# A change to a kernel

A Trainium2 kernel in raw Bass. Each change is traced through the code before it is run; then its result is given, and at the end why.

## The inputs

From the reference program:

~~~python
D_MODEL = 1024
BATCH = 1
SEQ = 256
DEPTH = 2
DEC_BATCH = 8
DEC_SEQ = 1
PAST_LEN = 2048
PAGE_SIZE = 128
D_MIX = 2 * D_MODEL
ML_WIDTH = 3 * D_MIX // 8
ML_HEADS = 6
ML_DH = ML_WIDTH // ML_HEADS
SSD_WIDTH = 3 * D_MIX // 8
SSD_HEADDIM = 64
SSD_HEADS = SSD_WIDTH // SSD_HEADDIM
SSD_STATE = 128
SSD_GROUPS = 2
SSD_CONV_DIM = SSD_WIDTH + 2 * SSD_GROUPS * SSD_STATE
CONV_W = 4
RET_WIDTH = D_MIX // 4
RET_HEADS = 4
RET_DH = RET_WIDTH // RET_HEADS
ROPE_BASE = 10000.0
CHUNK = 128
MEM_LEN = 256
CA_HEADS = 4
CA_DH = D_MODEL // CA_HEADS
D_FF = 11 * D_MODEL // 4
N_EXPERTS = 8
TOP_K = 2
D_EXPERT = D_FF // 2
N_DENSE = (DEPTH + 1) // 2
N_MOE = DEPTH // 2
D_IN_PROJ = 4 * ML_WIDTH + 2 * ML_HEADS + SSD_WIDTH + SSD_CONV_DIM + SSD_HEADS + 4 * RET_WIDTH
EPS = 1e-6
kernel_name = 'hybrid_mlstm_ssd_retention_decoder_step'
~~~

The reference program's inputs, by name, type and shape:

~~~text
x_prompt: float32 [1, 256, 1024]
x_sample: float32 [8, 1, 1024]
state_mlstm_c: float32 [2, 8, 6, 128, 128]
state_mlstm_n: float32 [2, 8, 6, 128]
state_mlstm_m: float32 [2, 8, 6]
state_ssd_conv: float32 [2, 8, 3, 1280]
state_ssd: float32 [2, 8, 12, 64, 128]
state_ret: float32 [2, 8, 4, 128, 128]
cache_mem_k: float32 [2, 8, 256, 4, 256]
cache_mem_v: float32 [2, 8, 256, 4, 256]
mem_prompt: float32 [1, 256, 1024]
norm_mix: float32 [2, 1024]
w_in: float32 [2, 1024, 7192]
ml_i_bias: float32 [2, 6]
ml_f_bias: float32 [2, 6]
ml_norm: float32 [2, 768]
ssd_conv_w: float32 [2, 4, 1280]
ssd_conv_b: float32 [2, 1280]
ssd_dt_bias: float32 [2, 12]
ssd_a_log: float32 [2, 12]
ssd_d: float32 [2, 12]
ssd_norm: float32 [2, 768]
ret_norm: float32 [2, 512]
w_out: float32 [2, 2048, 1024]
norm_ca: float32 [2, 1024]
norm_mem: float32 [2, 1024]
w_ca_q: float32 [2, 1024, 1024]
w_ca_k: float32 [2, 1024, 1024]
w_ca_v: float32 [2, 1024, 1024]
w_ca_o: float32 [2, 1024, 1024]
norm_ffn: float32 [2, 1024]
ffn_w_gate: float32 [1, 1024, 2816]
ffn_w_up: float32 [1, 1024, 2816]
ffn_w_down: float32 [1, 2816, 1024]
moe_w_router: float32 [1, 1024, 8]
moe_w_gate: float32 [1, 8, 1024, 1408]
moe_w_up: float32 [1, 8, 1024, 1408]
moe_w_down: float32 [1, 8, 1408, 1024]
norm_final: float32 [1024]
~~~

## The kernel

This version passes the check below. Parts that the changes do not touch are left out, as marked.

~~~python
from contextlib import ExitStack
import numpy as np
import concourse.bass as bass
from concourse import mybir
F32 = mybir.dt.float32
F32R = mybir.dt.float32r
ALU = mybir.AluOpType
ACT = mybir.ActivationFunctionType
AX = mybir.AxisListType
P = 128
D_MODEL, SEQ, DEPTH, NB = 1024, 256, 2, 8
PAST_LEN = 2048
KT = D_MODEL // P
NT = SEQ + NB
NH, SH, RH = 6, 12, 4
SP = SH // 2
# ... lines 17 to 19 left out
CONV_T = 10
EPS = 1e-6
MASKED = -30000.0
Q_ML, K_ML, V_ML, O_ML, Z, XBC, Q_R, K_R, V_R, G_R, N_PROJ = 0, 6, 12, 18, 24, 30, 40, 44, 48, 52, 56
B_T, C_T = 6, 8
# ... lines 25 to 35 left out
G_MIX, G_CA, G_MEM, G_FFN, G_ML, G_SSD, G_RET, CONV_B, CONV_K, D_SKIP = 0, 8, 16, 24, 32, 38, 44, 48, 58, 98
N_PAR = 104
C_ID, C_MASK, C_ONES, C_ROT, C_COS, C_SIN = 0, 128, 256, 384, 512, 776
C_RET, C_TIE, C_SEL2, C_EPS, N_CONST = 1040, 1040 + 4 * 384, 1040 + 4 * 384 + 64, 2640 + 768, 2640 + 768 + 2
UNITS = NH + SP + RH
STATE_SLOTS = 3
class Steps:
    def __init__(self, eng, sem):
        self.eng, self.sem, self.n, self.i, self.per = eng, sem, 0, None, 0
    def __call__(self, ins):
        self.n += 1
        ins.then_inc(self.sem, 1)
        self.eng.wait_ge(self.sem, self.n if self.i is None else self.i * self.per + self.n)
# ... lines 49 to 55 left out
        self.used, self.at, self.piece, self.i, self.half = [0] * SLOTS, 0, 0, None, 0
    def block(self):
        if self.at in EMPTY_PLACES:
            self.at += PAIR_EMPTY
        s = self.at % SLOTS
        self.at, self.used[s] = self.at + 1, self.used[s] + 1
# ... lines 62 to 71 left out
        self.half, self.piece = 1 - self.half, self.piece + 1
# ... lines 73 to 85 left out
def rounds(eng, r, l, expert, st=None, steps=0):
# ... lines 87 to 100 left out
def program(nc, t):
    with ExitStack() as ctx:
        def sb(name, cols, rows=P, dt=F32):
            return ctx.enter_context(nc.sbuf_tensor(name, [rows, cols], dt))
        def view(name, cols, dt, offset):
            return nc.alloc_sbuf_tensor_at(name, [P, cols], dt, offset=offset)
        def sem(name):
            return ctx.enter_context(nc.semaphore(name))
# ... lines 109 to 111 left out
        proj, projR = (view(n_, N_PROJ * NT, dt, base + 4 * KT * NT) for n_, dt in (("proj", F32), ("projR", F32R)))
# ... lines 113 to 116 left out
        conv = sb("conv", CONV_T * NT)
        tmp = sb("tmp", KT * NT)
        stream = sb("stream", STATE_SLOTS * 1024)
# ... lines 120 to 138 left out
        gbc = sb("gbc", 192)
        nnew = sb("nnew", 48)
        rden = sb("rden", 48)
        npr = sb("npr", NH)
        vA = sb("vA", 48)
        xds = sb("xds", 48)
        yT = sb("yT", NB)
# ... lines 146 to 148 left out
        ps = ctx.enter_context(nc.psum_tensor("ps", [P, 8 * 512], F32))
        dma_const, dma_small, dma_out = sem("dma_const"), sem("dma_small"), sem("dma_out")
        landed = [sem(f"landed{s}") for s in range(SLOTS)]
        hi_ready, lo_ready = sem("hi_ready"), sem("lo_ready")
        piece_done = sem("piece_done")
        state_in = [sem(f"state_in{s}") for s in range(STATE_SLOTS)]
        state_out = [sem(f"state_out{s}") for s in range(STATE_SLOTS)]
        mem_in = sem("mem_in")
        act_step, dve_step = sem("act_step"), sem("dve_step")
        gate_sum, lin_free = sem("gate_sum"), [sem("lin_free0"), sem("lin_free1")]
        sq_ready, ss_ready, rs_ready, h_full, h_high, h_ready, x_ready = (sem(n) for n in (
            "sq_ready", "ss_ready", "rs_ready", "h_full", "h_high", "h_ready", "x_ready"))
        gate_abs, gate_exp, gate_one, gate_log = (sem(n) for n in ("gate_abs", "gate_exp", "gate_one", "gate_log"))
        gate_rows, gate_cols, gate_cols_in, gate_sexp, gate_bc, gate_bc_in = (sem(n) for n in (
            "gate_rows", "gate_cols", "gate_cols_in", "gate_sexp", "gate_bc", "gate_bc_in"))
        k_scaled, gates_done, conv_acc, conv_done = (sem(n) for n in ("k_scaled", "gates_done", "conv_acc", "conv_done"))
        rot_ready, rot_used, rot_done = sem("rot_ready"), sem("rot_used"), sem("rot_done")
        nq_ready, nden_ready, nden_done = sem("nq_ready"), sem("nden_ready"), sem("nden_done")
        ml_scores, ml_w, ml_weighted, ml_num, ml_h, ml_state = (sem(n) for n in (
            "ml_scores", "ml_w", "ml_weighted", "ml_num", "ml_h", "ml_state"))
        ssd_cb, ssd_dt, ssd_xdt, ssd_L, ssd_w, ssd_S, ssd_y, ssd_h, ssd_state = (sem(n) for n in (
# ... lines 170 to 176 stand in the diff
        o_high, o_low = sem("o_high"), sem("o_low")
        ca_scores, ca_max, ca_exp, ca_p, ca_pt, ca_ptc, ca_o, ca_oc = (sem(n) for n in (
            "ca_scores", "ca_max", "ca_exp", "ca_p", "ca_pt", "ca_ptc", "ca_o", "ca_oc"))
        cs_k, cs_scores, cs_sc, cs_turn, cs_max, cs_exp, cs_p, cs_back, cs_backc, cs_v, cs_oc = (sem(n) for n in (
            "cs_k", "cs_scores", "cs_sc", "cs_turn", "cs_max", "cs_exp", "cs_p", "cs_back", "cs_backc", "cs_v", "cs_oc"))
        rt_logits, rt_max, rt_exp, rt_comb, rt_turn, rt_combT = (sem(n) for n in (
            "rt_logits", "rt_max", "rt_exp", "rt_comb", "rt_turn", "rt_combT"))
        ex_mask, ex_bc, gu_silu, gu_full, gu_high, gu_low, down_free = (sem(n) for n in (
            "ex_mask", "ex_bc", "gu_silu", "gu_full", "gu_high", "gu_low", "down_free"))
        y_out = sem("y_out")
        def bank(b, lo=0, n=512, rows=P, r0=0):
            return ps[r0:r0 + rows, b * 512 + lo:b * 512 + lo + n]
        def tile(buf, i, lo=0, n=NT, rows=P):
            return buf[0:rows, i * NT + lo:i * NT + lo + n]
        def tiles3(buf, i, n, lo=0, w=NT):
            return buf[:, i * NT:(i + n) * NT].rearrange("p (k t) -> p k t", k=n)[:, :, lo:lo + w]
        def c(at, n=P, rows=P):
            return const[0:rows, at:at + n]
        def pcol(l, at):
            return par[:, l * N_PAR + at:l * N_PAR + at + 1]
        def slot(s, lo=0, n=BLOCK):
# ... lines 198 to 203 stand in the diff
            s, landed_before, half, q, buf = r.next_piece()
            act.wait_ge(landed[s], landed_before * 16 + 16)
            if r.i is not None or q >= BUFS:
                act.wait_ge(piece_done, q + (1 - BUFS))
            act.activation(wH[:, buf * PIECE:(buf + 1) * PIECE], slot(s, half * PIECE, PIECE), ACT.Copy).then_inc(hi_ready, 1)
        def split_low(dve, r):
            s, _, half, q, buf = r.next_piece()
            dve.wait_ge(hi_ready, q + 1)
            dve.tensor_tensor(wL[:, buf * PIECE:(buf + 1) * PIECE], slot(s, half * PIECE, PIECE),
                              f32(wH[:, buf * PIECE:(buf + 1) * PIECE]), ALU.subtract).then_inc(lo_ready, 1)
        ident, ones = c(C_ID), c(C_ONES)
        mW, mS, mVK, mKW, mEM, mDN = (hT[:, a:b] for a, b in (
            (0, 384), (384, 768), (768, 1280), (1280, 1536), (1536, 1792), (1792, 2048)))
# ... lines 217 to 223 stand in the diff
        sig, full = [tile(tmp, i) for i in range(2)], [tile(tmp, 2 + i) for i in range(2)]
        lg = conv[:, 0:24]
        lin_of, piece_of, n, q = {}, {}, 0, 0
        for name, k, pieces in (("in", 56, 1), ("gates", 1, 0), ("out", KT, 2), ("memk", KT, 1), ("memv", KT, 1), ("q", KT, 1), ("o", KT, 1)):
            lin_of[name], piece_of[name] = n, q
            n, q = n + k, q + k * pieces
# ... lines 230 to 234 left out
        def _(sp):
# ... lines 236 to 251 left out
            for dst, name in ((const, "const"), (xT, "x"), (par, "par"), (wgate, "wgate")):
                sp.dma_start(dst[:, :], t[name]).then_inc(dma_const, 16)
            for dst, name in ((hpar, "hpar"), (nst, "nst"), (cst, "cst"), (m0, "m0"), (alog, "alog"), (wrt, "wrt")):
                sp.dma_start(dst[:, :], t[name]).then_inc(dma_small, 16)
# ... lines 256 to 307 left out
            sp.dma_start(t["y"], tmp[:, :]).then_inc(y_out, 16)
            sp.wait_ge(y_out, 16)
            sp.wait_ge(dma_out, 16 * DEPTH * OUTS)
            for s in range(STATE_SLOTS):
                sp.wait_ge(state_out[s], 16 * DEPTH * len([u for u in range(UNITS) if u % STATE_SLOTS == s]))
# ... lines 313 to 315 left out
        def _(pe):
            r = Ring()
            def lin_bank(n):
                if n >= 2:
                    pe.wait_ge(lin_free[n % 2], n // 2)
# ... lines 321 to 326 left out
            def product(dst, high, low, kts=KT, k0=0, k_all=KT):
                _, _, _, q, buf = r.next_piece()
# ... lines 329 to 351 left out
            for l in range(DEPTH):
                L0 = l * LIN
# ... lines 354 to 365 left out
                with pe.Fori(peel, IN_ITERS) as i:
                    r.i = i - peel if peel else i
                    for j in range(per):
                        n = n0 + j
                        pe.wait_ge(lin_free[n % 2], i * (per // 2) + n // 2)
# ... lines 371 to 379 left out
                for j in range(2 * RH):
# ... lines 381 to 383 left out
                    pe.matmul(bank(4 + n % 2, 0, NT), c(C_ROT), tile(proj, Q_R + j), start=True, stop=True).then_inc(rot_ready, 1)
                pe.wait_ge(gate_rows, l + 1)
                for j in range(3):
                    pe.transpose(bank(2, 6 * j, 6), grow[:, j * P:(j + 1) * P], ident[0:6, 0:6])
                for j in range(3):
                    ins = pe.transpose(bank(2, 18 + 12 * j, 12), arow[:, j * P:(j + 1) * P], ident[0:12, 0:12])
                ins.then_inc(gate_cols, 1)
                pe.wait_ge(gate_sexp, l + 1)
                for h in range(NH):
                    pe.matmul(bank(3, 24 * h, 24), ident[0:6, h:h + 1].to_broadcast([6, P]), smR[:, :], start=True, stop=True)
                for j in range(SP):
                    ins = pe.matmul(bank(3, 144 + 8 * j, 8), const[0:12, C_SEL2 + j * P:C_SEL2 + (j + 1) * P], small[:, 8:16],
                                    start=True, stop=True)
# ... lines 397 to 402 stand in the diff
                pe.wait_ge(rot_used, (l + 1) * 2 * RH)
                pe.wait_ge(nden_done, l + 1)
                def turn_vk(b, v, k):
                    for st in range(2):
                        pe.transpose(bank(b, st * P, P), tile(proj, v, st * P, P), ident)
                    for st in range(2):
                        ins = pe.transpose(bank(b, SEQ + st * P, P), tile(proj, k, st * P, P), ident)
# ... lines 410 to 413 left out
                def ml_a(h):
# ... lines 415 to 418 left out
                    scores(2, K_ML + h, Q_ML + h)
                    causal(bank(3, 0, 384), h, 6, negM)
                    pe.matmul(bank(4, 0, SEQ), ident[0:6, h:h + 1].to_broadcast([6, P]), negm[:, :], start=True, stop=True)
                    turn_vk(5, V_ML + h, K_ML + h).then_inc(ml_scores, 1)
                def ml_d(h):
                    n = l * NH + h
                    pe.wait_ge(ml_weighted, n + 1)
                    if h:
                        pe.wait_ge(ml_h, n)
                        pe.wait_ge(ml_state, n)
                    blocks3(bank(6, 0, SEQ), lambda st: mVK[:, st * P:(st + 1) * P], mS)
                    blocks3(bank(6, SEQ, SEQ), lambda st: ones, mS)
                    for st in range(2):
                        pe.matmul(bank(7, 0, P), mVK[:, st * P:(st + 1) * P], mKW[:, st * P:(st + 1) * P], start=st == 0, stop=st == 1)
                    for st in range(2):
                        ins = pe.matmul(bank(7, P, 1), mKW[:, st * P:(st + 1) * P], ones[:, 0:1], start=st == 0, stop=st == 1)
# ... lines 435 to 441 stand in the diff
                for j in range(SP):
                    n, g = l * SP + j, j // 3
                    if j:
                        pe.wait_ge(ssd_h, n)
                        pe.wait_ge(ssd_state, n)
                    if j % 3 == 0:
                        bT, cT = tile(conv, B_T + g), tile(conv, C_T + g)
                        pe.matmul(bank(2, 0, SEQ), bT[:, 0:P], cT[:, 0:SEQ], start=True, stop=True)
                        pe.matmul(bank(2, SEQ, P), bT[:, P:SEQ], cT[:, P:SEQ], start=True, stop=True)
                        for st in range(2):
                            ins = pe.transpose(bank(3, st * P, P), bT[:, st * P:(st + 1) * P], ident)
                        ins.then_inc(ssd_cb, 1)
                    pe.matmul(bank(4, 0, NT), const[0:12, C_SEL2 + j * P:C_SEL2 + (j + 1) * P], spx[:, NT:2 * NT],
                              start=True, stop=True).then_inc(ssd_dt, 1)
                    for hh in range(2):
                        causal(bank(6 + hh, 0, 384), 2 * j + hh, 12, cum_a)
                    pe.wait_ge(ssd_xdt, n + 1)
# ... lines 459 to 464 stand in the diff
                        blocks3(dst, lambda st: sXT[:, st * P + 64 * hh:st * P + 64 * hh + 64], sS[:, hh * 384:(hh + 1) * 384])
# ... lines 466 to 471 stand in the diff
                for h in range(RH):
                    n = l * RH + h
                    if h:
# ... lines 475 to 506 stand in the diff
                    for g in range(n_banks):
                        for j in range(per):
                            ins = pe.matmul(bank(2 + g, 0, NT), ones, tile(hT, g * per + j), start=j == 0, stop=j == per - 1)
                    ins.then_inc(post_ss, 1)
                pe.wait_ge(post_low, 3 * (l + 1))
                lows = [Q_ML + h for h in range(NH)] + [Z + j for j in range(SP)] + [Q_R + h for h in range(RH)]
                highs = [Y_HI[0] + h for h in range(NH)] + [Y_HI[1] + j for j in range(SP)] + [Y_HI[2] + h for h in range(RH)]
# ... lines 514 to 518 left out
                for n in (L0 + lin_of["memv"] + 6, L0 + lin_of["memv"] + 7):
                    pe.wait_ge(lin_free[n % 2], n // 2 + 1)
# ... lines 521 to 527 left out
                for n in (L0 + lin_of["q"] + 6, L0 + lin_of["q"] + 7):
                    pe.wait_ge(lin_free[n % 2], n // 2 + 1)
# ... lines 530 to 596 left out
                for n in (L0 + LIN - 2, L0 + LIN - 1):
                    pe.wait_ge(lin_free[n % 2], n // 2 + 1)
                def expert(i, ee):
                    def at(per, n):
                        return n if i is None else i * (2 * per) + n
                    gu0, dn0 = l * 2 * F_TILES + ee * F_TILES, l * 2 * KT + ee * KT
                    for f in range(F_TILES):
                        if f >= 2:
                            pe.wait_ge(gu_full, at(F_TILES, gu0 + f - 1))
                        for g in range(2):
                            product(bank(2 * g + f % 2, 0, NT), h_high_part, h_low_part)
                        if moe and f == 0:
                            pe.wait_ge(ex_mask, at(1, ee + 1))
                            pe.matmul(bank(6, 0, NT), ones[0:NE, :], combM, start=True, stop=True).then_inc(ex_bc, 1)
                    for j in range(KT):
                        if j >= 2:
                            pe.wait_ge(down_free, at(KT, dn0 + j - 1))
                        dst = bank(4 + j % 2, 0, NT)
                        if j == 0:
                            pe.wait_ge(gu_low, at(F_TILES, gu0 + F_TILES))
# ... lines 617 to 621 left out
        def _(act):
# ... lines 623 to 628 left out
            def norm(k, src, sq, w=NT, s0=0, q0=0):
                act.activation(tiles3(sq, q0, KT, 0, w), tiles3(src, s0, KT, 0, w), ACT.Square).then_inc(sq_ready, 1)
# ... lines 631 to 633 left out
            def high(k):
                for j in range(KT):
                    act.wait_ge(h_full, k * KT + j + 1)
                    act.activation(tile(hH, j), tile(tmp, j), ACT.Copy).then_inc(h_high, 1)
            def take(n, q, dst, src, ahead=True):
# ... lines 639 to 641 left out
                act.activation(dst, src, ACT.Copy).then_inc(lin_free[n % 2], 1)
            for _ in range(AHEAD):
                split_high(act, r)
            for l in range(DEPTH):
                L0 = l * LIN
# ... lines 647 to 655 left out
                with act.Fori(peel, IN_ITERS) as i:
                    r.i = i - peel if peel else i
                    for j in range(2 * SLOTS):
# ... lines 659 to 661 left out
                        act.activation(proj[:, bass.ds(i * (2 * SLOTS * NT) + j * NT, NT)], bank(n % 2, 0, NT), ACT.Copy).then_inc(lin_free[n % 2], 1)
                r.end(IN_ITERS - peel)
                act.wait_ge(lin_free[(L0 + 55) % 2], (L0 + 55) // 2 + 1)
                act.wait_ge(lin_free[(L0 + 54) % 2], (L0 + 54) // 2 + 1)
                act.activation(proj[:, K_ML * NT:V_ML * NT], proj[:, K_ML * NT:V_ML * NT], ACT.Copy, scale=P ** -0.5)
                act.activation(proj[:, K_R * NT:V_R * NT], proj[:, K_R * NT:V_R * NT], ACT.Copy, scale=P ** -0.5).then_inc(k_scaled, 1)
# ... lines 668 to 679 left out
                act.activation(conv[:, :], conv[:, :], ACT.Silu).then_inc(conv_done, 1)
                act.wait_ge(gate_cols_in, l + 1)
                for h in range(NH):
# ... lines 683 to 692 left out
                    act.activation(npr[:, h:h + 1], bank(7, P, 1), ACT.Copy).then_inc(ml_state, 1)
                for j in range(SP):
# ... lines 695 to 700 left out
                    for hh in range(2):
                        for q, (lo, hi) in enumerate(((0, P), (P, SEQ), (SEQ, 384))):
                            col = 18 + 12 * q + 2 * j + hh
# ... lines 704 to 706 left out
                    act.activation(tile(proj, V_ML + j, 0, P), bank(5, SEQ, P), ACT.Copy).then_inc(ssd_state, 1)
                for h in range(RH):
# ... lines 709 to 713 left out
                    act.activation(tile(proj, K_R + h, 0, P), bank(7, 0, P), ACT.Copy).then_inc(ret_h, 1)
                act.wait_ge(dec_y, (l + 1) * UNITS)
                for k, (y0, nt, n_banks, width) in enumerate(((Q_ML, NH, NH, P), (Z, SP, 2, 3 * P), (Q_R, RH, RH, P))):
# ... lines 717 to 723 left out
                    act.activation(tmp[:, 0:n_banks * NT], tmp[:, 0:n_banks * NT], ACT.Exp, scale=-0.5).then_inc(post_rs, 1)
# ... lines 725 to 733 left out
                act.activation(tiles3(projR, CA_MEMH, KT, 0, MEM), tiles3(proj, CA_MEMN, KT, 0, MEM), ACT.Copy).then_inc(mem_high, 1)
# ... lines 735 to 749 left out
                for h in range(CAH):
# ... lines 751 to 759 left out
                    act.activation(tiles3(proj, CA_O + 2 * h, 2, 0, SEQ), bank(4).rearrange("p (a t) -> p a t", a=2), ACT.Copy).then_inc(ca_oc, 1)
# ... lines 761 to 769 left out
                act.activation(tiles3(proj, CA_O, KT, SEQ, NB), bank(5, 128, 64).rearrange("p (a t) -> p a t", a=KT), ACT.Copy).then_inc(cs_oc, 1)
# ... lines 771 to 778 left out
                if l % 2 == 1:
                    act.wait_ge(rt_max, 1)
                    act.activation(conv[:, 24:48], conv[:, 24:48], ACT.Exp).then_inc(rt_exp, 1)
                act.wait_ge(dma_out, 16 * OUTS * (l + 1))
                def expert(i, ee):
                    def at(per, n):
# ... lines 785 to 787 left out
                    for f in range(F_TILES):
                        split_high(act, r)
                        split_high(act, r)
                        if f >= 2:
                            act.wait_ge(gu_full, at(F_TILES, gu0 + f - 1))
                        act.wait_ge(piece_done, at(PAIR_PIECES // 2, q0 + 2 * f + 2))
                        act.activation(sig[f % 2], bank(f % 2, 0, NT), ACT.Silu).then_inc(gu_silu, 1)
                        act.wait_ge(gu_full, at(F_TILES, gu0 + f + 1))
# ... lines 796 to 803 left out
        def _(dve):
# ... lines 805 to 814 left out
            def norm(k, k_h, gain):
                for ins in scale(k, xT, tmp, gain):
                    ins.then_inc(h_full, 1)
                if k < DEPTH * NORMS:
                    for j in range(KT):
                        dve.wait_ge(h_high, k_h * KT + j + 1)
                        dve.tensor_tensor(tile(hL, j), tile(tmp, j), f32(tile(hH, j)), ALU.subtract).then_inc(h_ready, 1)
            def add_to_x(n, q, j, pieces):
# ... lines 823 to 825 left out
                dve.tensor_tensor(tile(xT, j), bank(n % 2, 0, NT), tile(xT, j), ALU.add).then_inc(lin_free[n % 2], 1)
                if j == KT - 1:
                    for k in (n - 1, n):
                        dve.wait_ge(lin_free[k % 2], k // 2 + 1)
# ... lines 830 to 832 left out
            for l in range(DEPTH):
                L0 = l * LIN
# ... lines 835 to 850 left out
                dve.tensor_scalar(spx[:, NT:2 * NT], bank(b, 0, NT, 12, 64), hpar[64:76, 3 * l:3 * l + 1], None, ALU.add).then_inc(lin_free[b], 1)
                dve.wait_ge(lin_free[b], n // 2 + 1)
# ... lines 853 to 855 left out
                dve.tensor_scalar(spa[:, :], spu[:, :], 1.0, None, ALU.add).then_inc(gate_one, 1)
# ... lines 857 to 888 left out
                dve.tensor_scalar(arow[:, P:SEQ], arow[:, 0:P], cum_a[:, P - 1:P], None, ALU.add).then_inc(gate_rows, 1)
# ... lines 890 to 903 left out
                dve.tensor_copy(gbc[:, :], bank(3, 0, 192)).then_inc(gate_bc_in, 1)
                dve.wait_ge(gate_bc_in, l + 1)
                gb = gbc[:, 0:144].rearrange("p (h q b) -> p h q b", h=NH, q=3)
# ... lines 907 to 914 left out
                dve.tensor_tensor(r3(yT2[:, :]), nn, tiles3(proj, Q_ML, NH, SEQ, NB), ALU.mult).then_inc(nq_ready, 1)
                dve.wait_ge(nden_ready, l + 1)
                st(dve.scalar_tensor_tensor(out=r3(rden[:, :]), in0=r3(bank(6, 0, 48)), scalar=-1.0, in1=gb[:, :, 2, :], op0=ALU.mult, op1=ALU.max))
                st(dve.tensor_tensor(rden[:, :], bank(6, 0, 48), rden[:, :], ALU.max))
                dve.reciprocal(rden[:, :], rden[:, :]).then_inc(nden_done, 1)
                for k in range(CONV_T):
                    u, y = tile(proj, XBC + k), tile(conv, k)
                    def tap(i):
                        return pcol(l, CONV_K + 4 * k + i)
                    st(dve.tensor_scalar(y, u, tap(3), pcol(l, CONV_B + k), ALU.mult, ALU.add))
                    for d in range(1, 4):
                        w = cst[:, ((l * CONV_T + k) * 3 + 3 - d) * NB:((l * CONV_T + k) * 3 + 4 - d) * NB]
                        dve.scalar_tensor_tensor(out=y[:, d:SEQ], in0=u[:, 0:SEQ - d], scalar=tap(3 - d), in1=y[:, d:SEQ], op0=ALU.mult, op1=ALU.add)
                        st(dve.scalar_tensor_tensor(out=y[:, SEQ:NT], in0=w, scalar=tap(3 - d), in1=y[:, SEQ:NT], op0=ALU.mult, op1=ALU.add))
                st(dve.tensor_copy(cvp[:, :].rearrange("p (c i) -> p c i", i=3), tiles3(proj, XBC, CONV_T, SEQ - 3, 3)))
                old = cst[:, l * CONV_T * 24:(l + 1) * CONV_T * 24].rearrange("p (c i b) -> p c i b", c=CONV_T, i=3)
                for i in range(2):
                    st(dve.tensor_copy(old[:, :, i, :], old[:, :, i + 1, :]))
                st(dve.tensor_copy(old[:, :, 2, :], tiles3(proj, XBC, CONV_T, SEQ, NB)))
# ... lines 934 to 957 stand in the diff
                        for s_, at in ((0, SEQ - 1), (1, 383)):
# ... lines 959 to 967 stand in the diff
                    if h == 0:
# ... lines 969 to 1014 stand in the diff
                        ins = dve.scalar_tensor_tensor(out=tile(proj, y0 + j), in0=tile(proj, y0 + j), scalar=pcol(l, g0_ + j), in1=tile(tmp, j // per),
                                                       op0=ALU.mult, op1=ALU.mult)
                    gate = {0: o3, 2: g3}.get(k)
                    if gate is None:
                        ins.then_inc(post_y, 1)
# ... lines 1020 to 1026 left out
                for j in range(KT):
                    add_to_x(L0 + lin_of["out"] + j, Q0 + piece_of["out"] + 2 * j + 1, j, 2)
                for ins in scale(l * NORMS + 1, proj, proj, lambda j: pcol(l, G_MEM + j), MEM, CA_MEM, CA_MEMN):
# ... lines 1030 to 1032 left out
                dve.tensor_tensor(tiles3(projR, CA_MEMN, KT, 0, MEM), tiles3(proj, CA_MEMN, KT, 0, MEM),
                                  f32(tiles3(projR, CA_MEMH, KT, 0, MEM)), ALU.subtract).then_inc(mem_low, 1)
# ... lines 1035 to 1064 left out
                if moe:
# ... lines 1066 to 1073 left out
                    dve.tensor_tensor(x3, l3, conv[:, 48:51].unsqueeze(2).to_broadcast([P, 3, NE]), ALU.subtract).then_inc(rt_max, 1)
# ... lines 1075 to 1092 left out
                    dve.tensor_tensor(l3, w3, conv[:, 48:51].unsqueeze(2).to_broadcast([P, 3, NE]), ALU.mult).then_inc(rt_comb, 1)
# ... lines 1094 to 1097 left out
                def expert(i, ee):
                    def at(per, n):
# ... lines 1100 to 1103 left out
                    for f in range(F_TILES):
                        split_low(dve, r)
                        split_low(dve, r)
                        if moe and f == 0:
                            dve.wait_ge(ex_bc, at(1, ee + 1))
                            st(dve.tensor_copy(combB, bank(6, 0, NT)))
                        dve.wait_ge(gu_silu, at(F_TILES, gu0 + f + 1))
# ... lines 1111 to 1114 left out
                        dve.wait_ge(gu_high, at(F_TILES, gu0 + f + 1))
                        dve.tensor_tensor(tile(projR, FF_L + f), full[f % 2], f32(tile(projR, FF_H + f)), ALU.subtract).then_inc(gu_low, 1)
                    for j in range(KT):
                        for _ in range(2):
                            split_low(dve, r)
                        dve.wait_ge(piece_done, at(PAIR_PIECES // 2, q0 + 2 * F_TILES + 2 * j + 2))
                        dve.tensor_tensor(tile(xT, j), tile(xT, j), bank(4 + j % 2, 0, NT), ALU.add).then_inc(down_free, 1)
                rounds(dve, r, l, expert, st, 2 * (F_TILES + 1))
# ... lines 1123 to 1131 stand in the diff
            def load_state(l, u):
                pool.dma_start(state(u), t["states"][l, u]).then_inc(state_in[u % STATE_SLOTS], 16)
            for l in range(DEPTH):
                for u in range(STATE_SLOTS):
                    if l:
                        pool.wait_ge(state_out[u], 16 * (state_count(l, u) - 1))
                    load_state(l, u)
                pool.wait_ge(gate_rows, l + 1)
                pool.dma_start(t["o_mp"][l], small[0:6, 2:3]).then_inc(dma_out, 16)
                pool.dma_start(t["o_ms"][l], small[0:6, 24:32]).then_inc(dma_out, 16)
                pool.wait_ge(conv_acc, l + 1)
                pool.dma_start(t["o_cvp"][l], cvp[:, :]).then_inc(dma_out, 16)
# ... lines 1144 to 1179 stand in the diff
                pool.dma_start(t["o_mk"][l], tiles3(proj, CA_K, KT, 0, MEM)).then_inc(dma_out, 16)
                pool.dma_start(t["o_mv"][l], tiles3(proj, CA_VT, KT, 0, MEM)).then_inc(dma_out, 16)
                pool.wait_ge(dma_out, 16 * OUTS * (l + 1))
OUTS = 11
def state_count(l, u):
    s = u % STATE_SLOTS
    per = len([q for q in range(UNITS) if q % STATE_SLOTS == s])
    return l * per + u // STATE_SLOTS + 1
def constants():
    f = np.float32
# ... lines 1190 to 1200 left out
    for at, v in ((C_COS, np.cos(ang)), (C_SIN, np.sin(ang))):
# ... lines 1202 to 1215 left out
def lay_out(a):
# ... lines 1217 to 1221 left out
    def tiles(w):
# ... lines 1223 to 1234 left out
        for at, name in ((G_MIX, "norm_mix"), (G_CA, "norm_ca"), (G_MEM, "norm_mem"), (G_FFN, "norm_ffn"), (G_ML, "ml_norm"),
                         (G_SSD, "ssd_norm"), (G_RET, "ret_norm"), (CONV_B, "ssd_conv_b")):
# ... lines 1237 to 1247 left out
    for l in range(DEPTH):
        w = w_in[l]
        w3 = w.reshape(KT, P, -1).transpose(1, 0, 2)
# ... lines 1251 to 1257 left out
        w_main.append(blocks(main))
    o["wgate"], o["hpar"], o["w_in"] = wg.reshape(P, -1), hp.reshape(P, -1), np.stack(w_main)
    o["alog"] = np.asarray(a["ssd_a_log"]).T
    o["m0"] = np.asarray(a["state_mlstm_m"]).transpose(2, 0, 1).reshape(NH, -1)
    o["nst"] = np.asarray(a["state_mlstm_n"]).transpose(3, 0, 2, 1).reshape(P, -1)
    o["cst"] = np.asarray(a["state_ssd_conv"]).reshape(DEPTH, NB, 3, CONV_T, P).transpose(4, 0, 3, 2, 1).reshape(P, -1)
# ... lines 1264 to 1270 stand in the diff
    o["mem"] = fm(np.asarray(a["mem_prompt"])[0])
    o["w_out"] = np.stack([tiles(w).reshape(KT, P, BLOCK) for w in np.asarray(a["w_out"])])
    for name, src in (("w_q", "w_ca_q"), ("w_k", "w_ca_k"), ("w_v", "w_ca_v"), ("w_o", "w_ca_o")):
        o[name] = np.stack([blocks(w) for w in np.asarray(a[src])])
    ff = F_TILES * P
    experts = []
    for h in range(2):
        experts.append([np.asarray(a[n])[0][:, h * ff:(h + 1) * ff] for n in ("ffn_w_gate", "ffn_w_up")]
                       + [np.asarray(a["ffn_w_down"])[0][h * ff:(h + 1) * ff]])
    for e in range(NE):
        experts.append([np.asarray(a[n])[0, e] for n in ("moe_w_gate", "moe_w_up", "moe_w_down")])
    o["w_gu"] = np.stack([np.stack([tiles(g), tiles(u)], 2).reshape(F_TILES, P, BLOCK) for g, u, _ in experts])
    o["w_down"] = np.stack([tiles(d).reshape(KT, P, ff) for _, _, d in experts])
# ... lines 1284 to 1289 left out
def kernel(**inputs):
# ... lines 1291 to 1299 left out
    y = o["y"].reshape(P, KT, NT).transpose(2, 1, 0).reshape(NT, D_MODEL)
    pst = o["o_pst"].transpose(0, 2, 1, 3)
    s = o["o_states"].reshape(DEPTH, UNITS, P, NB, P).transpose(0, 3, 1, 2, 4)
    cv = o["o_cvs"].reshape(DEPTH, P, CONV_T, 3, NB).transpose(0, 4, 3, 2, 1).reshape(DEPTH, NB, 3, -1)
    cvp = o["o_cvp"].reshape(DEPTH, P, CONV_T, 3).transpose(0, 3, 2, 1).reshape(DEPTH, 1, 3, -1)
    mk, mv = (o[n].transpose(0, 3, 2, 1).reshape(DEPTH, 1, MEM, CAH, 2 * P) for n in ("o_mk", "o_mv"))
    out = (
        y[:SEQ][None], y[SEQ:][:, None],
# ... lines 1308 to 1313 stand in the diff
~~~

## The check

Each version is built for the chip and then run in the instruction-level simulator with its race detector on. The run must end, and the outputs must be finite and agree with the reference within bounds. A version can fail by a data race, a semaphore race, a deadlock, NaN or inf, wrong values, a read of memory that it has not written, or a refusal by the build. The simulator fills memory that was never written with NaN and refuses most reads of bytes that still belong to an earlier tile.

## Change 1, to the kernel above

~~~diff
--- before.py
+++ after.py
@@ -170,7 +170,7 @@
             "ssd_cb", "ssd_dt", "ssd_xdt", "ssd_L", "ssd_w", "ssd_S", "ssd_y", "ssd_h", "ssd_state"))
         ret_scores, ret_vk, ret_weighted, ret_num, ret_h = (sem(n) for n in (
             "ret_scores", "ret_vk", "ret_weighted", "ret_num", "ret_h"))
-        dec_diag, dec_bc, dec_S, dec_y = (sem(n) for n in ("dec_diag", "dec_bc", "dec_S", "dec_y"))
+        dec_bc, dec_S, dec_read, dec_y = (sem(n) for n in ("dec_bc", "dec_S", "dec_read", "dec_y"))
         post_sq, post_ss, post_rs, post_y, post_high, post_low = (sem(n) for n in (
             "post_sq", "post_ss", "post_rs", "post_y", "post_high", "post_low"))
         mem_full, mem_high, mem_low, v_turn, v_turned = (sem(n) for n in ("mem_full", "mem_high", "mem_low", "v_turn", "v_turned"))
@@ -198,6 +198,15 @@
             return ring[:, s * BLOCK + lo:s * BLOCK + lo + n]
         def state(u):
             return stream[:, (u % STATE_SLOTS) * 1024:(u % STATE_SLOTS + 1) * 1024]
+        def unit_bc(u):
+            if u < NH:
+                tiles = (proj, K_ML + u), (proj, Q_ML + u)
+            elif u < NH + SP:
+                g = (u - NH) // 3
+                tiles = (conv, B_T + g), (conv, C_T + g)
+            else:
+                tiles = (proj, K_R + u - NH - SP), (proj, Q_R + u - NH - SP)
+            return [tile(buf, i, SEQ, NB) for buf, i in tiles]
         def f32(ap):
             return ap.bitcast(F32)
         def split_high(act, r):
@@ -217,7 +226,7 @@
         sXD, sXT, sS, sXW, sY, sBT = (hT[:, a:b] for a, b in (
             (0, 264), (264, 520), (520, 1288), (1288, 1544), (1544, 1800), (1800, 2056)))
         sL = tmp[:, 0:768]
-        dB, dC = tmp[:, 0:1024], tmp[:, 1024:2048]
+        dP = tmp[:, 1024:1536]
         caP, caPT = conv[:, 0:512], conv[:, 1024:1536]
         csS, csP, csPT = conv[:, 512:576], conv[0:32, 576:832], conv[:, 832:896]
         combT, combM, combB = conv[0:8, 1024:1024 + NT], conv[0:8, 1300:1300 + NT], conv[:, 1600:1600 + NT]
@@ -397,6 +406,17 @@
                 ins.then_inc(gate_bc, 1)
                 pe.wait_ge(nq_ready, l + 1)
                 pe.matmul(bank(6, 0, 48), ones, yT2[:, :], start=True, stop=True).then_inc(nden_ready, 1)
+                for n in (L0 + lin_of["gates"] - 1, L0 + lin_of["gates"]):
+                    pe.wait_ge(lin_free[n % 2], n // 2 + 1)
+                def spread(u, half):
+                    n = 2 * (l * UNITS + u) + half
+                    if n > 2 * l * UNITS:
+                        pe.wait_ge(dec_read, n)
+                    for bk, col in enumerate(unit_bc(u)):
+                        for b in range(NB // 2):
+                            at = half * (NB // 2) + b
+                            ins = pe.matmul(bank(bk, b * P, P), col[:, at:at + 1].to_broadcast([P, P]), ident, start=True, stop=True)
+                    ins.then_inc(dec_bc, 1)
                 pe.wait_ge(k_scaled, l + 1)
                 pe.wait_ge(gate_cols_in, l + 1)
                 pe.wait_ge(gate_bc_in, l + 1)
@@ -435,7 +455,9 @@
                     ins.then_inc(ml_num, 1)
                 for h in range(NH):
                     ml_a(h)
+                    spread(h, 0)
                     ml_d(h)
+                    spread(h, 1)
                 pe.wait_ge(ml_h, (l + 1) * NH)
                 pe.wait_ge(ml_state, (l + 1) * NH)
                 pe.wait_ge(conv_done, l + 1)
@@ -459,6 +481,7 @@
                     for st in range(2):
                         ins = pe.transpose(bank(5, st * P, P), sXD[:, st * P:(st + 1) * P], ident)
                     ins.then_inc(ssd_L, 1)
+                    spread(NH + j, 0)
                     pe.wait_ge(ssd_S, n + 1)
                     for hh in range(2):
                         dst = ps[64 * hh:64 * hh + 64, 4 * 512:4 * 512 + SEQ]
@@ -466,6 +489,7 @@
                     for st in range(2):
                         ins = pe.matmul(bank(5, SEQ, P), sXW[:, st * P:(st + 1) * P], sBT[:, st * P:(st + 1) * P], start=st == 0, stop=st == 1)
                     ins.then_inc(ssd_y, 1)
+                    spread(NH + j, 1)
                 pe.wait_ge(ssd_h, (l + 1) * SP)
                 pe.wait_ge(ssd_state, (l + 1) * SP)
                 pe.wait_ge(rot_done, l + 1)
@@ -475,32 +499,15 @@
                         pe.wait_ge(ret_h, n)
                     scores(2, K_R + h, Q_R + h)
                     turn_vk(5, V_R + h, K_R + h).then_inc(ret_scores, 1)
+                    spread(NH + SP + h, 0)
                     pe.wait_ge(ret_weighted, n + 1)
                     pe.wait_ge(ret_vk, n + 1)
                     blocks3(bank(6, 0, SEQ), lambda st: mVK[:, st * P:(st + 1) * P], mS)
                     for st in range(2):
                         ins = pe.matmul(bank(7, 0, P), mKW[:, st * P:(st + 1) * P], mVK[:, st * P:(st + 1) * P], start=st == 0, stop=st == 1)
                     ins.then_inc(ret_num, 1)
+                    spread(NH + SP + h, 1)
                 pe.wait_ge(ret_h, (l + 1) * RH)
-                for u in range(UNITS):
-                    n = l * UNITS + u
-                    pe.wait_ge(dec_diag, n + 1)
-                    if u:
-                        pe.wait_ge(dec_y, n)
-                    for half in range(2):
-                        ins = pe.matmul(bank(2 + half), ones, dB[:, half * 512:(half + 1) * 512], start=True, stop=True)
-                    if u < NH + SP:
-                        for half in range(2):
-                            ins = pe.matmul(bank(4 + half), ones, dC[:, half * 512:(half + 1) * 512], start=True, stop=True)
-                        ins.then_inc(dec_bc, 1)
-                    else:
-                        h = u - NH - SP
-                        ins.then_inc(dec_bc, 1)
-                        pe.wait_ge(dec_S, n + 1)
-                        for b in range(NB):
-                            ins = pe.matmul(bank(6, b, 1), state(u)[:, b * P:(b + 1) * P], tile(proj, Q_R + h, SEQ + b, 1),
-                                            start=True, stop=True)
-                        ins.then_inc(dec_bc, 1)
                 pe.wait_ge(dec_y, (l + 1) * UNITS)
                 for k, (n_banks, per) in enumerate(((NH, 1), (2, 3), (RH, 1))):
                     pe.wait_ge(post_sq, 3 * l + k + 1)
@@ -934,24 +941,69 @@
                 dve.sem_inc(conv_acc, 1)
                 dve.wait_ge(conv_done, l + 1)
                 dve.wait_ge(gates_done, l + 1)
+                def unit_decay(u):
+                    S = state(u)
+                    S3 = S.rearrange("p (b f) -> p b f", b=NB)
+                    dve.wait_ge(state_in[u % STATE_SLOTS], 16 * state_count(l, u))
+                    if u < NH + SP:
+                        dec = gb[:, u, 1, :] if u < NH else gbc[:, 144 + (u - NH) * NB:144 + (u - NH + 1) * NB]
+                        st(dve.tensor_tensor(S3, S3, dec.unsqueeze(2).to_broadcast([P, NB, P]), ALU.mult))
+                    else:
+                        gamma = float(np.float32(1.0) - np.float32(2.0) ** np.float32(-5.0 - (u - NH - SP)))
+                        st(dve.tensor_scalar(S, S, gamma, None, ALU.mult))
+                def unit_half(u, half):
+                    n = l * UNITS + u
+                    S = state(u)[:, half * 512:(half + 1) * 512]
+                    if u < NH:
+                        a = vA[:, u * NB:(u + 1) * NB]
+                    elif u < NH + SP:
+                        a = xds[:, (u - NH) * NB:(u - NH + 1) * NB]
+                    else:
+                        a = tile(proj, V_R + u - NH - SP, SEQ, NB)
+                    dve.wait_ge(dec_bc, 2 * n + half + 1)
+                    for b in range(NB // 2):
+                        at = half * (NB // 2) + b
+                        ins = dve.scalar_tensor_tensor(out=S[:, b * P:(b + 1) * P], in0=bank(0, b * P, P), scalar=a[:, at:at + 1],
+                                                       in1=S[:, b * P:(b + 1) * P], op0=ALU.mult, op1=ALU.add)
+                    ins.then_inc(dec_S, 1)
+                    dve.wait_ge(dec_S, 2 * n + half + 1)
+                    dve.tensor_tensor(dP, S, bank(1), ALU.mult).then_inc(dec_read, 1)
+                    dve.wait_ge(dec_read, 2 * n + half + 1)
+                    st(dve.tensor_reduce(yT[:, half * (NB // 2):(half + 1) * (NB // 2)], dP.rearrange("p (b f) -> p b f", b=NB // 2), AX.X, ALU.add))
+                    if half == 0:
+                        return
+                    if u < NH:
+                        ins = dve.tensor_tensor(tile(proj, Q_ML + u, SEQ, NB), yT[:, :], rden[:, u * NB:(u + 1) * NB], ALU.mult)
+                    elif u < NH + SP:
+                        j = u - NH
+                        st(dve.scalar_tensor_tensor(out=yT[:, :], in0=tile(conv, j, SEQ, NB), scalar=pcol(l, D_SKIP + j), in1=yT[:, :], op0=ALU.mult, op1=ALU.add))
+                        ins = dve.tensor_tensor(tile(proj, Z + j, SEQ, NB), tile(proj, Z + j, SEQ, NB), yT[:, :], ALU.mult)
+                    else:
+                        ins = dve.tensor_copy(tile(proj, Q_R + u - NH - SP, SEQ, NB), yT[:, :])
+                    ins.then_inc(dec_y, 1)
+                    dve.wait_ge(dec_y, n + 1)
                 for h in range(NH):
                     n = l * NH + h
+                    unit_decay(h)
                     dve.wait_ge(ml_w, n + 1)
                     dve.tensor_tensor(mS, mW, bank(2, 0, 384), ALU.mult)
                     dve.tensor_scalar(mKW[:, 0:P], mVK[:, SEQ:384], mW[:, SEQ - 1:SEQ], None, ALU.mult)
                     dve.tensor_scalar(mKW[:, P:SEQ], mVK[:, 384:512], mW[:, 383:384], None, ALU.mult).then_inc(ml_weighted, 1)
+                    unit_half(h, 0)
                     dve.wait_ge(ml_num, n + 1)
                     st(dve.scalar_tensor_tensor(out=mDN, in0=bank(6, SEQ, SEQ), scalar=-1.0, in1=mEM, op0=ALU.mult, op1=ALU.max))
                     st(dve.tensor_tensor(mDN, bank(6, SEQ, SEQ), mDN, ALU.max))
                     st(dve.reciprocal(mDN, mDN))
                     dve.tensor_tensor(tile(proj, Q_ML + h, 0, SEQ), bank(6, 0, SEQ), mDN, ALU.mult).then_inc(ml_h, 1)
+                    unit_half(h, 1)
                 dve.wait_ge(ml_h, (l + 1) * NH)
                 for j in range(SP):
                     n, g = l * SP + j, j // 3
                     dve.wait_ge(ssd_dt, n + 1)
                     dve.tensor_tensor(sXD, tile(conv, j), bank(4, 0, NT), ALU.mult).then_inc(ssd_xdt, 1)
                     dve.wait_ge(ssd_xdt, n + 1)
-                    dve.tensor_copy(xds[:, j * NB:(j + 1) * NB], sXD[:, SEQ:NT])
+                    st(dve.tensor_copy(xds[:, j * NB:(j + 1) * NB], sXD[:, SEQ:NT]))
+                    unit_decay(NH + j)
                     dve.wait_ge(ssd_w, n + 1)
                     for hh in range(2):
                         dve.tensor_tensor(sS[:, hh * 384:(hh + 1) * 384], sL[:, hh * 384:(hh + 1) * 384], bank(2, 0, 384), ALU.mult)
@@ -959,9 +1011,11 @@
                             ins = dve.tensor_scalar(sXW[:, s_ * P + 64 * hh:s_ * P + 64 * hh + 64], sXT[:, s_ * P + 64 * hh:s_ * P + 64 * hh + 64],
                                                     sL[:, hh * 384 + at:hh * 384 + at + 1], None, ALU.mult)
                     ins.then_inc(ssd_S, 1)
+                    unit_half(NH + j, 0)
                     dve.wait_ge(ssd_y, n + 1)
                     st(dve.scalar_tensor_tensor(out=sY, in0=tile(conv, j, 0, SEQ), scalar=pcol(l, D_SKIP + j), in1=bank(4, 0, SEQ), op0=ALU.mult, op1=ALU.add))
                     dve.tensor_tensor(tile(proj, Z + j, 0, SEQ), tile(proj, Z + j, 0, SEQ), sY, ALU.mult).then_inc(ssd_h, 1)
+                    unit_half(NH + j, 1)
                 for h in range(RH):
                     n = l * RH + h
                     dve.wait_ge(ret_scores, n + 1)
@@ -969,46 +1023,13 @@
                         dve.wait_ge(ssd_state, (l + 1) * SP)
                     w0 = C_RET + h * 384
                     dve.tensor_tensor(mS, bank(2, 0, 384), c(w0, 384), ALU.mult)
+                    unit_decay(NH + SP + h)
                     dve.wait_ge(ret_vk, n + 1)
                     dve.tensor_scalar(mKW[:, 0:P], mVK[:, SEQ:384], c(w0 + SEQ - 1, 1), None, ALU.mult)
                     dve.tensor_scalar(mKW[:, P:SEQ], mVK[:, 384:512], c(w0 + 383, 1), None, ALU.mult).then_inc(ret_weighted, 1)
+                    for half in range(2):
+                        unit_half(NH + SP + h, half)
                 dve.wait_ge(ret_h, (l + 1) * RH)
-                for u in range(UNITS):
-                    n = l * UNITS + u
-                    S = state(u)
-                    S3 = S.rearrange("p (b f) -> p b f", b=NB)
-                    dve.wait_ge(state_in[u % STATE_SLOTS], 16 * state_count(l, u))
-                    if u < NH:
-                        dec, a = gb[:, u, 1, :], vA[:, u * NB:(u + 1) * NB]
-                    elif u < NH + SP:
-                        j = u - NH
-                        dec, a = gbc[:, 144 + j * NB:144 + (j + 1) * NB], xds[:, j * NB:(j + 1) * NB]
-                    else:
-                        h = u - NH - SP
-                        dec, a = None, tile(proj, K_R + h, SEQ, NB)
-                    if dec is None:
-                        gamma = float(np.float32(1.0) - np.float32(2.0) ** np.float32(-5.0 - h))
-                        st(dve.tensor_scalar(S, S, gamma, None, ALU.mult))
-                    else:
-                        st(dve.tensor_tensor(S3, S3, dec.unsqueeze(2).to_broadcast([P, NB, P]), ALU.mult))
-                    bcs = n + sum(1 for q in range(n) if q % UNITS >= NH + SP)
-                    dve.wait_ge(dec_bc, bcs + 1)
-                    for b in range(NB):
-                        ins = dve.scalar_tensor_tensor(out=S[:, b * P:(b + 1) * P], in0=bank(2, b * P, P), scalar=a[:, b:b + 1],
-                                                       in1=S[:, b * P:(b + 1) * P], op0=ALU.mult, op1=ALU.add)
-                    ins.then_inc(dec_S, 1)
-                    dve.wait_ge(dec_S, n + 1)
-                    if u < NH + SP:
-                        st(dve.tensor_tensor(dB, S, ps[:, 4 * 512:6 * 512], ALU.mult))
-                        st(dve.tensor_reduce(yT[:, :], dB.rearrange("p (b f) -> p b f", b=NB), AX.X, ALU.add))
-                    if u < NH:
-                        dve.tensor_tensor(tile(proj, Q_ML + u, SEQ, NB), yT[:, :], rden[:, u * NB:(u + 1) * NB], ALU.mult).then_inc(dec_y, 1)
-                    elif u < NH + SP:
-                        st(dve.scalar_tensor_tensor(out=yT[:, :], in0=tile(conv, j, SEQ, NB), scalar=pcol(l, D_SKIP + j), in1=yT[:, :], op0=ALU.mult, op1=ALU.add))
-                        dve.tensor_tensor(tile(proj, Z + j, SEQ, NB), tile(proj, Z + j, SEQ, NB), yT[:, :], ALU.mult).then_inc(dec_y, 1)
-                    else:
-                        dve.wait_ge(dec_bc, bcs + 2)
-                        dve.tensor_copy(tile(proj, Q_R + h, SEQ, NB), bank(6, 0, NB)).then_inc(dec_y, 1)
                 for k, (y0, nt, per, g0_) in enumerate(((Q_ML, NH, 1, G_ML), (Z, SP, 3, G_SSD), (Q_R, RH, 1, G_RET))):
                     dve.wait_ge(post_rs, 3 * l + k + 1)
                     for j in range(nt):
@@ -1123,9 +1144,6 @@
                 dve.wait_ge(down_free, (2 * KT, 2 * KT + NE * KT)[l])
                 dve.sem_inc(x_ready, 1)
             norm(DEPTH * NORMS, 3 * DEPTH, lambda j: par[:, DEPTH * N_PAR + j:DEPTH * N_PAR + j + 1])
-        def store_state(pool, l, u):
-            pool.wait_ge(dec_S, l * UNITS + u + 1)
-            pool.dma_start(t["o_states"][l, u], state(u)).then_inc(state_out[u % STATE_SLOTS], 16)
         @block.gpsimd
         def _(pool):
             pool.wait_ge(dma_const, 64)
@@ -1144,36 +1162,21 @@
                 pool.dma_start(t["o_cvs"][l], cst[:, l * CONV_T * 24:(l + 1) * CONV_T * 24]).then_inc(dma_out, 16)
                 pool.wait_ge(nden_done, l + 1)
                 pool.dma_start(t["o_ns"][l], nnew[:, :]).then_inc(dma_out, 16)
-                pool.wait_ge(ml_state, (l + 1) * NH)
-                pool.dma_start(t["o_np"][l], npr[:, :]).then_inc(dma_out, 16)
-                pool.dma_start(t["o_pst"][l, :, 0:NH, :], tiles3(proj, K_ML, NH, 0, P)).then_inc(dma_out, 16)
-                pool.wait_ge(ssd_state, (l + 1) * SP)
-                pool.dma_start(t["o_pst"][l, :, NH:NH + SP, :], tiles3(proj, V_ML, SP, 0, P)).then_inc(dma_out, 16)
+                for u in range(UNITS):
+                    pool.wait_ge(dec_S, 2 * (l * UNITS + u + 1))
+                    pool.dma_start(t["o_states"][l, u], state(u)).then_inc(state_out[u % STATE_SLOTS], 16)
+                    if u + STATE_SLOTS < UNITS:
+                        pool.wait_ge(state_out[u % STATE_SLOTS], 16 * state_count(l, u))
+                        load_state(l, u + STATE_SLOTS)
+                    if u == NH:
+                        pool.wait_ge(ml_state, (l + 1) * NH)
+                        pool.dma_start(t["o_np"][l], npr[:, :]).then_inc(dma_out, 16)
+                        pool.dma_start(t["o_pst"][l, :, 0:NH, :], tiles3(proj, K_ML, NH, 0, P)).then_inc(dma_out, 16)
+                    if u == NH + SP:
+                        pool.wait_ge(ssd_state, (l + 1) * SP)
+                        pool.dma_start(t["o_pst"][l, :, NH:NH + SP, :], tiles3(proj, V_ML, SP, 0, P)).then_inc(dma_out, 16)
                 pool.wait_ge(ret_h, (l + 1) * RH)
                 pool.dma_start(t["o_pst"][l, :, NH + SP:UNITS, :], tiles3(proj, K_R, RH, 0, P)).then_inc(dma_out, 16)
-                for u in range(UNITS):
-                    n = l * UNITS + u
-                    if u < NH:
-                        bcol, ccol = tile(proj, K_ML + u, SEQ, NB), tile(proj, Q_ML + u, SEQ, NB)
-                    elif u < NH + SP:
-                        g = (u - NH) // 3
-                        bcol, ccol = tile(conv, B_T + g, SEQ, NB), tile(conv, C_T + g, SEQ, NB)
-                    else:
-                        bcol, ccol = tile(proj, V_R + u - NH - SP, SEQ, NB), None
-                    if u:
-                        pool.wait_ge(dec_y, n)
-                    for dst, col in ((dB, bcol), (dC, ccol)):
-                        if col is not None:
-                            ins = pool.tensor_tensor(dst.rearrange("p (b f) -> p b f", b=NB), ident.unsqueeze(1).to_broadcast([P, NB, P]),
-                                                     col.unsqueeze(2).to_broadcast([P, NB, P]), ALU.mult)
-                    ins.then_inc(dec_diag, 1)
-                    if u:
-                        store_state(pool, l, u - 1)
-                        if u - 1 + STATE_SLOTS < UNITS:
-                            pool.wait_ge(state_out[(u - 1) % STATE_SLOTS], 16 * state_count(l, u - 1))
-                            load_state(l, u - 1 + STATE_SLOTS)
-                pool.wait_ge(dec_y, (l + 1) * UNITS)
-                store_state(pool, l, UNITS - 1)
                 pool.wait_ge(piece_done, LAYER_PIECE[l] + piece_of["memk"])
                 pool.dma_start(tiles3(proj, CA_MEM, KT, 0, MEM), t["mem"]).then_inc(mem_in, 16)
                 pool.wait_ge(v_turn, l + 1)
@@ -1264,7 +1267,7 @@
     o["wrt"] = np.asarray(a["moe_w_router"])[0].reshape(KT, P, NE).transpose(1, 0, 2).reshape(P, -1)
     ml = np.asarray(a["state_mlstm_c"]).transpose(0, 2, 3, 1, 4)
     sd = np.asarray(a["state_ssd"]).reshape(DEPTH, NB, SP, P, P).transpose(0, 2, 3, 1, 4)
-    rt = np.asarray(a["state_ret"]).transpose(0, 2, 3, 1, 4)
+    rt = np.asarray(a["state_ret"]).transpose(0, 2, 4, 1, 3)
     o["states"] = np.concatenate([ml, sd, rt], 1).reshape(DEPTH, UNITS, P, NB * P)
     o["kc"] = np.asarray(a["cache_mem_k"]).reshape(DEPTH, NB, MEM, KT, P).transpose(0, 1, 4, 3, 2).reshape(DEPTH, NB, P, -1)
     o["vc"] = np.asarray(a["cache_mem_v"]).reshape(DEPTH, NB, 2, P, D_MODEL).transpose(0, 1, 3, 2, 4).reshape(DEPTH, NB, P, -1)
@@ -1308,6 +1311,6 @@
         pst[:, None, 0:NH], o["o_np"].transpose(0, 2, 1)[:, None], o["o_mp"][:, None, :, 0], cvp,
         pst[:, NH:NH + SP].reshape(DEPTH, 1, SH, 64, P), pst[:, None, NH + SP:], mk, mv,
         s[:, :, 0:NH], o["o_ns"].reshape(DEPTH, P, NH, NB).transpose(0, 3, 2, 1), o["o_ms"].transpose(0, 2, 1), cv,
-        s[:, :, NH:NH + SP].reshape(DEPTH, NB, SH, 64, P), s[:, :, NH + SP:],
+        s[:, :, NH:NH + SP].reshape(DEPTH, NB, SH, 64, P), s[:, :, NH + SP:].swapaxes(-1, -2),
     )
     return tuple(np.ascontiguousarray(v) for v in out)
~~~

### Trace

1. The diff in order.
   - Semaphores: `dec_diag` goes, `dec_read` comes.
   - `unit_bc(u)` names two eight-column operands per unit.
   - `dB`, `dC` become `dP = tmp[:, 1024:1536]`.
   - PE: a two-value `lin_free` wait; `spread(u, half)` writes banks 0 and 1 and increments `dec_bc`; calls stand in the ML, SSD and retention loops; the old unit loop goes.
   - DVE: `unit_decay`, `unit_half`; calls in the three loops; `xds` copy now under `st`; the old unit loop goes.
   - Pool: `store_state` and the diagonal builder go; a new store/load loop waits on `dec_S`.
   - Host: retention state is transposed on the way in and out.

2. The arithmetic of `spread`. The stationary operand is `col[:, at:at + 1].to_broadcast([P, P])`, moving `ident`, so out[m, f] = sum over k of col[k]·ident[k, f] = col[f] on every partition. The old `ones` times diagonal gave the same matrix. A broadcast stationary operand is already used with `ident[0:6, h:h + 1]`. Each half fills 4·128 = 512 fp32 columns, one bank. Every matmul has `start=True` and nothing accumulates, so cleared bits do no harm. The operands are legal.

3. Does retention still mean the same? Before, S[k, v] took `in0` = v, scalar = k. Now `transpose(0, 2, 4, 1, 3)` puts v on partitions and k on the free axis; bank 0 holds K_R, the scalar is V_R, bank 1 holds Q_R, and the sum over f gives y[v]. Output `swapaxes(-1, -2)` restores [k, v]. Gamma uses u - 12, which is h. The values agree.

4. Banks 0 and 1 before the first spread. PE waits for `lin_free` of n = L0 + 55 and L0 + 56, one of each parity. The older 54 is covered by the count of its own parity. Later units wait `dec_read >= 2 * (l * UNITS + u) + half`: for layer 0, unit 0 half 1 waits 1, unit 7 half 0 waits 14, unit 15 half 1 waits 31. DVE increments `dec_read` from the product reading bank 1, after `dec_S` covered the bank 0 reads. For layer 1, unit 0 half 0 has n = 32, equal to the base, and skips the wait. Between them PE waited `dec_y` of 16 in layer 0. No bank conflict appears here.

5. Can PE and DVE block each other? ML, h = 0: PE runs `ml_a`, `spread(0, 0)` to `dec_bc` 1, then waits `ml_weighted`. DVE increments that before waiting `dec_bc` 1, then reaches `dec_read` 1 and waits `ml_num`. PE's `ml_d` gives `ml_num`, then `spread(0, 1)` waits `dec_read` 1, already given. At h = 5, PE issues `spread(5, 1)` before `ml_h` is awaited, and DVE increments `ml_h` before `unit_half(5, 1)`. SSD has the same shape with `ssd_S` before half 0 and `ssd_h` before half 1. In retention `ret_weighted` precedes both halves, and `spread(.., 1)` follows matmuls needing nothing more from DVE. Last trip: unit 15 waits `dec_bc` 32. No cycle is seen in the printed lines.

6. Source columns. `spread` follows PE's waits on `k_scaled`, `conv_done` for SSD and `rot_done` for retention. DVE overwrites columns 256..263 of a Q tile only after `dec_bc` reached 2n + 2, by when both halves were read. ACT's state copies take columns 0..127. B and C tiles of `conv` are not written by these loops. These reads are ordered.

7. Scratch. `sL` is `tmp[:, 0:768]`, and `dP` starts at 1024, so they are disjoint. Product, `dec_read` wait, `st` reduce, then the next half: `dP` and `yT` are ordered on DVE. `xds` now has a wait before it serves as a per-partition scalar; the Trainium skill's Vector page warns that DRAIN alone does not make that read safe.

8. Pool progress. `dec_S` counts two per unit: unit 0 gives 2, unit 7 gives 16, unit 15 gives 32; Pool waits `2 * (l * UNITS + u + 1)`, the same numbers. Loads for units 0..2 precede; unit 3 is loaded after unit 0's store, so `unit_decay(3)` is fed. The `ml_state` wait at u = 6 and the `ssd_state` wait at u = 12 concern completed phases. `dma_out` still receives 11 per layer. No hang.

9. The removed Pool block carried `pool.wait_ge(dec_y, n)` before `store_state(pool, l, u - 1)` and the reload. Who now protects a state slot's last read? Unit 0, slot 0, layer 0. DVE: `ins.then_inc(dec_S, 1)` for half 1 makes `dec_S` 2. Only afterwards comes `dve.tensor_tensor(dP, S, bank(1), ALU.mult).then_inc(dec_read, 1)`, reading `stream` columns 512..1023 of slot 0. Pool: `wait_ge(dec_S, 2)`, store with `state_out[0]` += 16, `wait_ge(state_out[0], 16)`, then `load_state(l, 3)`, which writes columns 0..1023 of slot 0.

10. Is there a path from that product to the load? Its only signal is `dec_read` 2; later come the `st` steps and `dec_y` 1. Pool waits for none of these between `dec_S` 2 and the load. `state_out[0]` comes from the store DMA, which itself depends only on `dec_S` 2. Two readers of the slot, store and product, are harmless together, but the store's completion says nothing about the product. Half 0's product is covered, since it precedes half 1's `dec_S` on DVE and was waited through `dec_read` 1.

11. Middle and last trips. Unit 6, slot 0: `dec_S` 14 releases store and reload of unit 9, while the half 1 product signals `dec_read` 14, unseen by Pool. Unit 12 reloads unit 15 in the same way after `dec_S` 26. Units 13 to 15 have no reload in the layer; in layer 1 the first loads follow the end-of-layer waits. The gap thus recurs for units 0 to 12. A DMA store takes about 2 µs fixed per the Trainium skill's DMA page, so in time the product probably ends first and values stay right; that is timing, not an order.

12. Weighing. Arithmetic, counts, banks and progress hold in the printed lines. The missing order between DVE's half 1 read of the state slot and Pool's reload write exists on every schedule, first at unit 0 against unit 3's load. A race detector following semaphores should report SBUF `stream` there, before any value differs. The forecast is a data race.

Verdict before the run: it fails with a data race (chance of passing: 9 in 100).

### Result

The version failed with a data race.

~~~text
RaceCondition: Single-core race (core 0)
WRITE(stream) without proper synchronization with prior op READ(stream) which is DVE instruction #238, but this WRITE is only synchronized with DVE instructions through #237. The current op is SDMA packets on SWDGE queue 0 (qPoolDynamic) engines 0,1,2,3,4,5,6,7,8,9,10,11,12,13,14,15 (#9 on engine 0).
Prior Instruction I-12662 : DVE TensorTensor wait:S[dec_S]>=2 out=[dt.float32@tmp_set+1024:[[2112, 128], [1, 512]]] in=[dt.float32@stream_set+512:[[3072, 128], [1, 512]], dt.float32@ps_set+512:[[4096, 128], [1, 512]]] op=AluOpType.mult  update:S[dec_read]++1
Current Instruction I-15649 :  PL DMACopy wait:S[state_out0]>=16 out=[dt.float32@stream_set:[[3072, 128], [1, 1024]]] in=[dt.float32@states_dram_set+393216:[[1024, 128], [1, 1024]]] queue=qPoolDynamic mode=Copy oob_is_err=True cce_op=AluOpType.bypass single_packet=False ant_dge_precooked=False  update:S[state_in0]+=16
~~~

## Trying a fix

Steps 9 and 10 found it: the named write reloads slot 0 for unit 3 after `state_out0` 16; the named read is unit 0's half 1 product, signalled by `dec_read` 2. Pool must wait for `dec_read`, which follows `dec_S` on DVE, for every unit.

~~~diff
--- before.py
+++ after.py
@@ -1164,5 +1164,5 @@
                 pool.dma_start(t["o_ns"][l], nnew[:, :]).then_inc(dma_out, 16)
                 for u in range(UNITS):
-                    pool.wait_ge(dec_S, 2 * (l * UNITS + u + 1))
+                    pool.wait_ge(dec_read, 2 * (l * UNITS + u + 1))
                     pool.dma_start(t["o_states"][l, u], state(u)).then_inc(state_out[u % STATE_SLOTS], 16)
                     if u + STATE_SLOTS < UNITS:
~~~

Each unit gives two `dec_read` increments, so the count reads 2, 14 and 32 for units 0, 6 and 15. DVE waits for `dec_S` before the product, so store and reload follow both the state writes and the last read. The product needs no later Pool work, so no cycle arises. The risk is a second fault hidden by the first, such as output DMAs of `proj` tiles against left-out writers, since the Pool order changed. Chance of passing: 87 in 100.

The patched version passed the check.

The run confirms that waiting for `dec_read` removes the race; the patched version was not run on a chip. It cures the fault with more order than needed: the store only reads the slot, yet it now also waits for the half 1 product. A `dec_read` wait placed before `load_state(l, u + STATE_SLOTS)`, with the `dec_S` wait kept before the store, would order only the reload. Within a layer `if u + STATE_SLOTS < UNITS` limits the reload to units 0 to 12. The slots of units 13 to 15 of layer 0 are loaded again only at the start of layer 1, and whether the original waits already order those loads rests partly on left-out lines.

## Why change 1 failed

The deciding rule comes from the message, and the code confirms it: a write must be synchronized with the prior read of the same bytes, and a wait on an increment made before that read does not supply this. Before the change, `pool.wait_ge(dec_y, n)` stood ahead of the store and the reload.

On a chip the order is equally missing, but the store's roughly 2 µs fixed cost, per the Trainium skill's DMA page, would probably let the product finish first; harm is possible, not shown (not run).

The trace in hindsight. Steps 9 and 10 decided it, and they hold. Step 11 holds in its range too: reloads follow units 0 to 12, with `dec_S` 2, 14 and 26 at units 0, 6 and 12. The reload's offset 393216 is 3 · 128 · 1024, which is unit 3 of layer 0.

Step 11's claim about layer 1's first loads and step 6's claims about ACT rest partly on left-out lines. In the patched version the first claim no longer needs them, since the wait for `dec_read` also covers units 13 to 15. Step 8's 11 `dma_out` increments per layer can all be counted in the printed Pool lines: `o_mp`, `o_ms`, `o_cvp`, `o_cvs`, `o_ns`, `o_np`, three for `o_pst`, `o_mk` and `o_mv`.

The passing run of the patched version settles, for the simulator, the open doubts on banks 0 and 1, progress, `dP` and the retention transpose.

To carry over. When a consumer's wait on a late "unit done" semaphore is replaced by one on an earlier "data written" semaphore, check every read of the buffer after that earlier increment, not only the writes, before the slot is refilled.
